# A change to a kernel

A Trainium2 kernel in raw Bass. Each change is traced through the code before it is run; then its result is given, and at the end why.

## The inputs

From the reference program:

~~~python
D_MODEL = 1024
BATCH = 1
SEQ = 256
DEPTH = 1
ATT_HEADS = 8
HEAD_DIM = 64
ATT_WIDTH = ATT_HEADS * HEAD_DIM
CONV_GROUPS = 8
CONV_WIDTH = D_MODEL - ATT_WIDTH
CONV_K = 3
FFN_CONV_K = 3
D_FF = 2816
Q_BLOCK = 128
RMS_EPS = 1e-6
IN_COLS = 3 * ATT_WIDTH + 3 * CONV_WIDTH + 2 * D_MODEL
IN_SPLITS = (ATT_WIDTH, 2 * ATT_WIDTH, 3 * ATT_WIDTH,
             3 * ATT_WIDTH + CONV_WIDTH, 3 * ATT_WIDTH + 2 * CONV_WIDTH,
             3 * ATT_WIDTH + 3 * CONV_WIDTH, 3 * ATT_WIDTH + 3 * CONV_WIDTH + D_MODEL)
GDN_HEADS = 8
GDN_DK = 128
GDN_DV = 128
GDN_CONV = 4
GDN_CHUNK = 64
FOX_HEADS = 8
FOX_DH = 128
FOX_BLOCK = 128
D_FF_2 = 4 * D_MODEL
EPS = 1e-6
GDN_QK_W = GDN_HEADS * GDN_DK
GDN_V_W = GDN_HEADS * GDN_DV
FOX_W = FOX_HEADS * FOX_DH
IN_SPLITS_2 = (GDN_QK_W, GDN_QK_W, GDN_V_W, GDN_V_W, GDN_HEADS, GDN_HEADS,
             FOX_W, FOX_W, FOX_W, FOX_HEADS, D_MODEL, D_MODEL)
N_IN = sum(IN_SPLITS_2)
_drawn_inputs = setup_inputs
def setup_inputs(seed=0):
    out = dict(first_inputs(seed))
    for name, value in second_inputs(seed + 1).items():
        if name != "x":
            out[name + "_2"] = value
    return out
def setup_inputs(seed=0):
    import zlib
    import numpy as np
    out = dict(_drawn_inputs(seed))
    spreads = {}
    factors = {'norm_mix_g_2': 7.848,
     'gdn_norm_g_2': 8.0,
     'fox_q_norm_g_2': 21.394,
     'fox_k_norm_g_2': 8.0,
     'norm_mlp_g_2': 16.811}
    for name, (base, spread) in spreads.items():
        noise = np.random.default_rng([zlib.crc32(name.encode()), seed]).standard_normal(out[name].shape)
        drawn = base * np.exp(spread * noise) if base else spread * noise
        out[name] = __import__('jax').numpy.asarray(drawn.astype(out[name].dtype))
    for name, factor in factors.items():
        out[name] = (out[name] * factor).astype(out[name].dtype)
    return out
~~~

## The kernel

This version passes the check below. Parts that the changes do not touch are left out, as marked.

~~~python
from contextlib import ExitStack
import concourse.bass as bass
from concourse import mybir
F32 = mybir.dt.float32
F32R = mybir.dt.float32r
ALU = mybir.AluOpType
ACT = mybir.ActivationFunctionType
AX = mybir.AxisListType.X
P = 128
T = 256
D = 1024
DC = D // P
NH = 8
# ... lines 14 to 17 left out
NEG = -1e30
KB = 1024
NRAW = 3
NW = 3
AHEAD = 2
MAIN = 3
class Queue:
    def __init__(self, sem, in_turn=False):
# ... lines 26 to 32 stand in the diff
                continue
            sem, v = t
            if self.seen.get(sem.name, 0) < v:
                self.seen[sem.name] = v
                self.prog.append(lambda e, s=sem, v=v: e.wait_ge(s, v))
    def do(self, fn, *toks, sig=True):
        self.wait(toks)
        if self.in_turn and self.n:
            self.wait([self.now()])
        if not sig:
            self.prog.append(fn)
            return None
        self.n += 1
        self.prog.append(lambda e, s=self.sem: fn(e).then_inc(s, 1))
        return (self.sem, self.n)
# ... lines 48 to 52 left out
def two_blocks(nc, x, norm_mix_pre, w_in, conv_mix_w, w_att_branch, w_conv_branch, w_out, norm_mix_post,
# ... lines 54 to 57 left out
    with ctx:
        base = 16640
# ... lines 60 to 71 left out
        RAW = [fixed(f"raw{i}", [P, 8, 256]) for i in range(NRAW)]
        WH = [fixed(f"wh{i}", [P, 8, 256], F32R) for i in range(NW)]
        WL = [fixed(f"wl{i}", [P, 8, 256], F32R) for i in range(NW)]
        XH = fixed("xh", [P, 8, T], F32R)
        XL = fixed("xl", [P, 8, T], F32R)
        XRES = fixed("xres", [P, 2, D])
        XS = fixed("xs", [P, 2, D])
        FG = fixed("fg", [P, 2, D])
        GP = fixed("gp", [P, D])
        ident = fixed("ident", [P, P])
        ones = fixed("ones", [P, P])
        TRI = fixed("tri", [P, P])
# ... lines 84 to 91 left out
        COLS = fixed("cols", [P, 276])
        ss = fixed("ss", [P, 4])
        rs = fixed("rs", [P, 4])
        npow = fixed("npow", [P, 16])
# ... lines 96 to 98 left out
        DEC = fixed("dec", [P, 4, 8])
        CG = {"mix": 0, "ffn": 8, "mix2": 16, "mlp2": 24, "cmix": 32, "gn": 44, "fq": 45, "fk": 46,
              "cfa": 47, "cfg": 113, "gdn": 179}
        R0 = off["p"]
        assert base + R0 + 80 * KB <= nc.sbuf_usable_end, (base + R0 + 80 * KB, nc.sbuf_usable_end)
        def reg(name, shape, kb, dt=F32):
            return at(name, shape, R0 + kb * KB, dt)
# ... lines 106 to 112 stand in the diff
        def tr(o, i, *toks, sig=False):
            return pe.do(lambda e: e.transpose(o, i, ident[:]), *toks, sig=sig)
        def afn(o, i, f, *toks, **kw):
            return act.do(lambda e: e.activation(o, i, f, **kw), *toks)
        def tt(q, o, a, b, op, *toks):
            return q.do(lambda e: e.tensor_tensor(o, a, b, op), *toks)
        def ts(q, o, a, s1, s2, op0, op1, *toks):
            if op1 is None:
                return q.do(lambda e: e.tensor_scalar(o, a, s1, None, op0), *toks)
            return q.do(lambda e: e.tensor_scalar(o, a, s1, s2, op0, op1), *toks)
        def stt(o, a, s, b, op0, op1, *toks):
            return dve.do(lambda e: e.scalar_tensor_tensor(o, a, s, b, op0, op1), *toks)
# ... lines 125 to 128 left out
        n_dma = [0]
        def load(q, dst, src):
            s = sem(f"ld{n_dma[0]}")
            n_dma[0] += 1
            q.prog.append(lambda e: e.dma_start(dst, src).then_inc(s, 16))
# ... lines 134 to 143 stand in the diff
        chunks = "a (c p) -> (a c) p"
        row(R1[0:8, :], norm_mix_pre.rearrange(chunks, p=P))
        row(R1[8:16, :], norm_ffn_pre.rearrange(chunks, p=P))
        row(R1[16:24, :], norm_mix_g_2.rearrange(chunks, p=P))
        row(R1[24:32, :], norm_mlp_g_2.rearrange(chunks, p=P))
        row(R1[32:44, :], conv_mix_w[0].rearrange(chunks, p=P))
        row(R1[44:45, :], gdn_norm_g_2)
        row(R1[45:46, :], fox_q_norm_g_2)
        row(R1[46:47, :], fox_k_norm_g_2)
        for k in range(3):
            row(R2[22 * k:22 * k + 22, :], conv_ffn_w[0, k:k + 1, 0:DFF1].rearrange(chunks, p=P))
            row(R3[22 * k:22 * k + 22, :], conv_ffn_w[0, k:k + 1, DFF1:2 * DFF1].rearrange(chunks, p=P))
        row(R4[0:96, :], gdn_conv_w_2[0].rearrange(chunks, p=P))
        hb_in = [load(act, hb[:, i, :], v[0].partition_broadcast(P))
                 for i, v in enumerate((gdn_dt_bias_2, gdn_a_log_2, fox_f_bias_2))]
        def setm(ap, v, *toks):
            return pool.do(lambda e: e.memset(ap, v), *toks)
        def sel(ap, cmp, fill, base_, pattern, cm, *toks):
            return pool.do(lambda e: e.affine_select(out=ap, in_=ap, compare_op=cmp, fill=fill, base=base_,
                                                     pattern=pattern, channel_multiplier=cm), *toks)
        k = setm(ident[:], 0.0)
        c_id = sel(ident[:], ALU.not_equal, 1.0, 0, [[-1, P]], 1, k)
        c_np = setm(npow[:], -0.5)
        c_on = setm(ones[:], 1.0)
        k = setm(TRI[:], 1.0)
        c_tri = sel(TRI[:], ALU.is_ge, 0.0, 0, [[-1, P]], 1, k)
        late = []
        def late_constants():
            k = setm(UF[:], 1.0)
            late.append(sel(UF[:], ALU.is_ge, 0.0, 0, [[1, P]], -1, k))
            for m, cmp, b_, st, cm in ((UI, ALU.is_ge, 0, 1, -1), (USM, ALU.is_gt, 0, 1, -1), (UL, ALU.is_gt, 0, -1, 1)):
# ... lines 175 to 178 left out
                else:
                    late.append(setm(m[64:128, 0:64], 0.0, k))
            k = setm(ONEB[:], 0.0)
            late.append(setm(ONEB[0:64, 0, :], 1.0, k))
            late.append(setm(ONEB[64:128, 1, :], 1.0, k))
            k = setm(MK3[:], 0.0)
            for b in (0, 256):
                late.append(sel(MK3[:, b:b + 128], ALU.is_ge, NEG, 0, [[-1, P]], 1, k))
            k = setm(ML[:], 0.0)
            for i, b in enumerate((2, 4, 8, 16, 32)):
                nb = P // (2 * b)
                v = ML[:, i, :].rearrange("p (n z b) -> p n z b", z=2, b=b)[:, :, 0, :]
                k2 = setm(v, -1.0, k)
                k2 = sel(v, ALU.is_ge, 0.0, -b, [[-2 * b, nb], [0, b]], 1, k2)
                late.append(sel(v, ALU.is_ge, 0.0, 2 * b - 1, [[2 * b, nb], [0, b]], -1, k2))
            k = setm(M1T[:], 0.0)
            v = M1T[:].rearrange("p (n z) -> p n z", z=2)[:, :, 1]
            late.append(sel(v, ALU.not_equal, -1.0, 0, [[-2, 64]], 1, k))
        raw_sem = [sem(f"rw{i}") for i in range(NRAW)]
        raw_cnt = [0] * NRAW
        raw_free = [[] for _ in range(NRAW)]
        w_free = [[] for _ in range(NW)]
# ... lines 201 to 207 stand in the diff
            sp.wait(raw_free[s])
            raw_cnt[s] += 16
            dst, src = RAW[s][:, 0:u["kc"], :], u["src"]
            sp.prog.append(lambda e: e.dma_start(dst, src).then_inc(raw_sem[s], 16))
            u["raw"] = (raw_sem[s], raw_cnt[s])
        def do_prep(i):
            u = units[i]
            s, w, kc = i % NRAW, i % NW, u["kc"]
            u["ready"] = []
            half = (kc + 1) // 2
            for a, b in ((0, half), (half, kc)):
                h = afn(WH[w][:, a:b, :], RAW[s][:, a:b, :], ACT.Copy, u["raw"], w_free[w])
# ... lines 220 to 235 stand in the diff
        def run_units():
            for i, u in enumerate(units):
                while state["load"] < min(len(units), i + AHEAD + NRAW):
                    if state["load"] - state["prep"] >= NRAW:
                        break
                    do_load(state["load"])
                    state["load"] += 1
                while state["prep"] < min(len(units), i + AHEAD + 1):
# ... lines 244 to 251 left out
                if u["before"]:
                    u["before"]()
                w, kc, k0 = i % NW, u["kc"], u["k0"]
                bk = state["bank"] % MAIN
                if u["first"]:
                    pe.wait(bank_free[bk])
                whole = u["first"] and u["last"]
                tok = None
# ... lines 260 to 267 stand in the diff
                            wh, wl = wh[:, c * P:(c + 1) * P], wl[:, c * P:(c + 1) * P]
                            trio = ((wh, xh), (wh, xl), (wl, xh))
                        else:
                            xh, xl = xh[:, c * P:(c + 1) * P], xl[:, c * P:(c + 1) * P]
                            trio = ((xh, wh), (xh, wl), (xl, wh))
                        for j, (l, r) in enumerate(trio):
# ... lines 274 to 310 stand in the diff
        def split(hi, lo, src, toks, free=(), q=None):
# ... lines 312 to 317 stand in the diff
            return xt_tok[q]
        qT = reg("qT", [P, 4, T], 0)
        kT = reg("kT", [P, 4, T], 4)
        vS = reg("vS", [P, 2, 512], 8)
        ccs = [reg(f"ccs{i}", [P, 2, T], 12 + 2 * i) for i in range(2)]
        pp = reg("pp", [P, 2, T], 16)
        cvy = reg("cvy", [P, 2, T], 18)
        att = [[reg(f"at{n}{i}", [P, 384], 25 + 1.5 * (2 * n + i)) for i in range(2)] for n in range(4)]
        ycH = reg("ycH", [P, 4, T], 37, F32R)
        ycL = reg("ycL", [P, 4, T], 41, F32R)
        oH = reg("oH", [P, 4, T], 45, F32R)
        oL = reg("oL", [P, 4, T], 49, F32R)
        sga = reg("sga", [P, 8, T], 53)
# ... lines 331 to 356 stand in the diff
                                                  ACT.Copy, scale=scale), t)
                tk[key, i] = k
                return [k]
            return evac
        for i in range(2):
            unit(w_cols(w, 0, 8, A0 + 256 * i), 8, "B", XH, XL, xt_of, keep(qT, "q", i, 0.125))
        for i in range(2):
            unit(w_cols(w, 0, 8, A1 + 256 * i), 8, "B", XH, XL, xt_of, keep(kT, "k", i))
        for i in range(2):
            def v_evac(ps, t, i=i):
                k = afn(vS[:, :, 256 * i:256 * i + 256], ps[:].rearrange("p (a n) -> p a n", a=2), ACT.Copy, t)
                tk["v", i] = k
                return [k]
            unit(w_cols(w, 0, 8, A2 + 256 * i), 8, "A", XH, XL, xt_of, v_evac)
        def cc_evac(ps, t):
            k = afn(ccs[0][:].rearrange("p c t -> p (c t)"), ps[:], ACT.Copy, t, tk.get("pp"))
            tk["cc"] = k
            return [k]
        def cx_evac(i):
            def evac(ps, t):
                c0 = CG["cmix"]
# ... lines 378 to 466 stand in the diff
            unit(w_cols(w, 0, 8, C2 + 256 * i), 8, "B", XH, XL, xt_of, cx_evac(i))
            unit(w_cols(w, 0, 8, C0 + 256 * i), 8, "B", XH, XL, xt_of, cb_evac(i))
        def gate_evac(dst, key, i, f=ACT.Sigmoid):
            def evac(ps, t):
                k = afn(dst, ps[:].rearrange("p (c t) -> p c t", c=2), f, t, tk.get(("free", key, i)))
                tk[key, i] = k
# ... lines 473 to 479 stand in the diff
                       sgc[i % 2][:].rearrange("p c t -> p (c t)"), ALU.mult, t, tk["gc", i])
                tk["free", "gc", i + 2] = k
                tk["mc", i] = k
                return [k]
# ... lines 484 to 495 stand in the diff
                sl = slice(2 * i, 2 * i + 2)
                m = mt[i % 2]
                if i == 0:
# ... lines 499 to 515 stand in the diff
            def evac(ps, t):
                qs = []
                for a in range(2):
                    qs.append(afn(FG[:, a, 256 * i:256 * i + 256], ps[:, a * 256:(a + 1) * 256], ACT.Square, t,
                                  tk.get("fg_free"), accum_out=gv_[:, 11, a, i:i + 1]))
                g = GP[:, 256 * i:256 * i + 256]
                k = tt(dve, FG[:, :, 256 * i:256 * i + 256], ps[:].rearrange("p (a n) -> p a n", a=2), mid(g, 2), ALU.mult,
                       qs, tk[gtok])
                tk[key, i] = [qs, k]
                return [k]
            return evac
        def post_norm(key):
            al = [tk[key, i] for i in range(4)]
            r = [dve.do(lambda e, a=a: e.tensor_reduce(ss[:, a:a + 1], gv_[:, 11, a, 0:4], AX, ALU.add), al)
                 for a in range(2)]
            k = ts(pool, rs[:, 0:2], ss[:, 0:2], 1.0 / D, 1e-6, ALU.mult, ALU.add, r)
            k = tt(pool, rs[:, 2:4], rs[:, 0:2], npow[:, 0:2], ALU.pow, k)
            return [stt(XRES[:, a, :], FG[:, a, :], rs[:, 2 + a:3 + a], XRES[:, a, :], ALU.mult, ALU.add, k, al)
                    for a in range(2)]
        tk["g_post"] = load(sp, GP[:], norm_mix_post[0].partition_broadcast(P))
        for i in range(4):
            unit(w_cols(w_out[0], 0, 8, 256 * i), 8, "A", XH, XL, m_of, post_evac(i, "po", "g_post"))
        fH = reg("fH", [P, FC1, T], 0, F32R)
        fL = reg("fL", [P, FC1, T], 22, F32R)
        ya = [reg(f"ya{i}", [P, 2, T], 44 + 2 * i) for i in range(2)]
        yg = [reg(f"yg{i}", [P, 2, T], 48 + 2 * i) for i in range(2)]
        f_tok = [None] * FC2
        def second_norm():
# ... lines 544 to 547 left out
            sp.wait(k)
# ... lines 549 to 552 left out
        def conv_evac(dst, cbase, nch, taps, c0, key, fin):
            def evac(ps, t):
                ys = []
                for j in range(2):
                    def wc(n, c=c0 + j):
                        return COLS[:, cbase + nch * n + c:cbase + nch * n + c + 1]
                    ys.append(afn(dst[:, j, :], ps[:, j * 256:(j + 1) * 256], ACT.Identity, t, tk.get(("free", key)),
                                  tk.get("ffn_f"), scale=wc(taps - 1)))
                done = []
                for j in range(2):
                    def wc(n, c=c0 + j):
                        return COLS[:, cbase + nch * n + c:cbase + nch * n + c + 1]
                    y = ys
                    for d in range(1, taps):
                        y = stt(dst[:, j, d:T], ps[:, j * 256:j * 256 + T - d], wc(taps - 1 - d), dst[:, j, d:T], ALU.mult,
                                ALU.add, y)
                    done.append(y)
                fin(done)
                return [y]
            return evac
        for i in range(FC1 // 2):
            def fin_a(done, i=i):
# ... lines 575 to 586 stand in the diff
            unit(w_cols(w_up[0], 0, 8, DFF1 + 256 * i), 8, "B", XH, XL, xt_of,
                 (lambda ps, t, i=i, f=fin_g: conv_evac(yg[i % 2], CG["cfg"], FC1, 3, 2 * i, ("x", i), f)(ps, [t, tk.get(("free", "yg", i))])))
        def f_of(q):
            return f_tok[q]
        for i in range(4):
            for n, (r0, kc) in enumerate(((0, 8), (8, 8), (16, 6))):
                unit(w_cols(w_down[0], r0 * P, kc, 256 * i), kc, "A", fH, fL, f_of, post_evac(i, "po2", "g_post2"),
                     k0=r0, first=n == 0, last_=n == 2)
# ... lines 595 to 599 left out
        fv = reg("fv", [P, 2, D], 40)
# ... lines 601 to 620 left out
        def third_norm():
# ... lines 622 to 626 left out
            sp.wait(tk["b2"])
# ... lines 628 to 632 left out
        def softplus(dst, src, tmp, toks, sign=1.0):
# ... lines 634 to 638 left out
        def small_side():
            b = 3
            ps = PS[b]
            pe.wait(bank_free[b])
# ... lines 643 to 686 left out
            pe.wait([g, late, bank_free[b]])
            for a in range(2):
                mm(ps5[:, 8 * a:8 * a + 8], UI[:], G_g[:, a, :], True, True, loose=True)
                mm(ps5[:, 16 + 8 * a:24 + 8 * a], UL[:], G_g[:, a, :], True, True, loose=True)
                for c in range(2):
                    n = 2 * a + c
                    t = mm(ps5[:, 32 + 8 * n:40 + 8 * n], ONEB[:, c, :], G_g[:, a, :], True, True,
                           sig=a == 1 and c == 1, loose=True)
            v2 = "p (a h) -> p a h"
            k = dve.do(lambda e: e.tensor_copy(G_G, ps5[:, 0:16].rearrange(v2, a=2)), t, g)
            k0 = afn(G_eG, G_G, ACT.Exp, k)
            k1 = afn(G_dec, ps5[:, 16:32].rearrange(v2, a=2), ACT.Exp, k)
            k2 = afn(DEC[:], ps5[:, 32:64].rearrange("p (a h) -> p a h", a=4), ACT.Exp, k, tk["b2"])
# ... lines 700 to 720 left out
        def head_sq(src, i, key, toks):
# ... lines 722 to 724 left out
            pe.wait(bank_free[b])
# ... lines 726 to 747 left out
        def bcast(col2, bank, toks, colof=None):
# ... lines 749 to 776 left out
        def fox_attention():
            st = {}
            def scores(h):
                b = 3 + h % 2
                S = PS[b]
                i = h % 2
                cr = tt(pool, CR[i][:], CX[:], HM[:, h:h + 1].broadcast_to([64, T]), ALU.mult, tk["CX"], tk["HM"],
                        st.get(("s", h - 2)))
                pe.wait([tk["fq", h], tk["fk", h], bank_free[b], tk["CL"]])
                mm(S[:, 0:128], fq[:, h, 0:128], fk[:, h, 0:128], True, False, loose=True)
                mm(S[:, 0:128], CL[:, 0:128], CR[i][:, 0:128], False, True, cr, loose=True)
                mm(S[:, 128:384], fq[:, h, 128:256], fk[:, h, :], True, False, loose=True)
                t = mm(S[:, 128:384], CL[:, 128:256], CR[i][:], False, True, sig=True, loose=True)
                st["s", h] = t
                s = sS[i]
                k = tt(dve, s[:], S[:, 0:384], MK3[:], ALU.add, t, st.get(("p", h - 2)))
                bank_free[b] = [k]
                m0 = stt2[:, 6, 2 * i:2 * i + 2]
                l0 = stt2[:, 7, 2 * i:2 * i + 2]
                ks = []
                for n, (u, v) in enumerate(((0, 128), (128, 384))):
                    r = dve.do(lambda e, n=n, u=u, v=v: e.tensor_reduce(m0[:, n:n + 1], s[:, u:v], AX, ALU.max, negate=True), k,
                               st.get(("n", h - 2)))
                    ks.append(afn(s[:, u:v], s[:, u:v], ACT.Exp, r, bias=m0[:, n:n + 1], accum_out=l0[:, n:n + 1]))
                r = dve.do(lambda e: e.reciprocal(l0, l0), ks)
                ns = [ts(dve, s[:, u:v], s[:, u:v], l0[:, n:n + 1], None, ALU.mult, None, r)
                      for n, (u, v) in enumerate(((0, 128), (128, 384)))]
                st["n", h] = ns
# ... lines 805 to 813 left out
            def values(h):
                i, b = h % 2, 6
                O = PS[b]
                mm(O[:, 0:256], fv[:, 0, h * P:(h + 1) * P], sT[i][:, 0:256], True, False, st["t", h], tk["fv", h // 2],
                   bank_free[b], loose=True)
                t = mm(O[:, 128:256], fv[:, 1, h * P:(h + 1) * P], sT[i][:, 256:384], False, True, sig=True, loose=True)
                st["o", h] = t
                s = split(obH[:, h, :], obL[:, h, :], O[:, 0:256], [t], tk["b2"])
                bank_free[b] = s
                tk["ob", h] = s
# ... lines 824 to 921 left out
        def prologue(a, g, al, f0):
# ... lines 923 to 930 left out
            pe.wait([al[h, n] for h in hs for n in range(4)])
# ... lines 932 to 981 left out
        def scan():
# ... lines 983 to 988 left out
            for c in range(4):
# ... lines 990 to 992 left out
                for g in range(2):
                    hs = range(4 * g, 4 * g + 4)
# ... lines 995 to 999 left out
                    for j, h in enumerate(hs):
                        mm(PS[bQ][rows_, j * P:(j + 1) * P], qd[:, h, cols_], Scur[:, h, :], j == 0, False, bank_free[bQ],
                           loose=True)
# ... lines 1003 to 1011 left out
                for g in range(2):
                    hs = range(4 * g, 4 * g + 4)
                    hsl = slice(4 * g, 4 * g + 4)
                    bQ, bS = 5 + g, 3 + g
                    pe.wait([st["kv", g], tokP["att", a, g], tokP["kd", a, g]])
# ... lines 1017 to 1024 left out
                    for j, h in enumerate(hs):
                        t = mm(PS[bQ][rows_, j * P:(j + 1) * P], gq[rows_, h, cols_], VN[rows_, h, :], False, j == 3,
                               sig=j == 3, loose=True)
                    st["vn", g] = t
                    st["r", g] = t
                    k = afn(oSv[rows_, a, hsl, :], PS[bQ][rows_, :].rearrange("p (h d) -> p h d", h=4), ACT.Copy, t, ends)
# ... lines 1031 to 1033 left out
                yield
# ... lines 1035 to 1037 left out
            ks = []
            for a in range(2):
                for h in range(NH):
                    ks.append(afn(jk[:, h, :], oSv[:, a, h, :], ACT.Square, alls, st.get(("sn", 0)), st.get(("sn", 1)),
                                  ks[-1:], accum_out=os_[:, a, h:h + 1]))
            k = ts(pool, os_, os_, 1.0 / 128, 1e-6, ALU.mult, ALU.add, ks)
            k = tt(pool, gv_[:, 8, :, :], os_, npow[:].rearrange("p (a h) -> p a h", a=2), ALU.pow, k)
            yield
# ... lines 1046 to 1052 stand in the diff
                    for a in range(2):
                        h = 2 * i + j
                        t = tr(PS[b][:, j * 256 + a * P:j * 256 + (a + 1) * P], oSv[:, a, h, :], sc, bank_free[b],
                               sig=j == 1 and a == 1)
                tmp = VN[:].rearrange("p h d -> p (h d)")[:, (i % 2) * 512:(i % 2) * 512 + 512]
                zz = gz[:, 2 * i:2 * i + 2, :].rearrange("p c t -> p (c t)")
                k = stt(tmp, PS[b][:], COLS[:, CG["gn"]:CG["gn"] + 1], zz, ALU.mult, ALU.mult, t, tk["gz", i],
                        st.get(("oa", i - 2)), st["vn", 0], st["vn", 1])
                bank_free[b] = [k]
                s = split(XH[:, 2 * i:2 * i + 2, :].rearrange("p c t -> p (c t)"),
                          XL[:, 2 * i:2 * i + 2, :].rearrange("p c t -> p (c t)"), tmp, [k], [tk["xt2"]])
                st["oa", i] = s
                tk["oa", 2 * i] = tk["oa", 2 * i + 1] = s
                if i % 2:
                    yield
        def ob_of(q):
            return tk["ob", q]
        def yb_evac(i):
            def evac(ps, t):
# ... lines 1072 to 1077 left out
        def start_gdn():
            drain()
# ... lines 1080 to 1088 left out
        for i in range(4):
            unit(w_cols(w2, 0, 8, GTB + 256 * i), 8, "B", XH, XL, xt_of, gate_evac(sgb[i % 2][:], "gb", i),
                 before=start_gdn if i == 0 else None)
# ... lines 1092 to 1103 left out
        def end_gdn():
            tk["xt2"] = pe.now()
            drain()
            tk["gdn_end"] = fence()
        def ya_evac(i):
            def evac(ps, t):
                sl = slice(2 * i, 2 * i + 2)
# ... lines 1111 to 1113 left out
                k2 = tt(pool, v, v, mbv[:, sl, :], ALU.add, k, tk["mb", i])
# ... lines 1115 to 1118 left out
        for i in range(4):
            unit(w_cols(w_proj_gdn_2[0], 0, 8, 256 * i), 8, "B", XH, XL, oa_of, ya_evac(i),
                 before=end_gdn if i == 0 else None)
# ... lines 1122 to 1124 left out
        def wo2_evac(i):
            def evac(ps, t):
                v = XRES[:, :, 256 * i:256 * i + 256]
                k = tt(dve, v, v, ps[:].rearrange("p (a n) -> p a n", a=2), ALU.add, t)
                res[i] = k
                return [k]
            return evac
        for i in range(4):
            unit(w_cols(w_out_2[0], 0, 8, 256 * i), 8, "A", mH, mL, m2_of, wo2_evac(i))
        f2H = reg("f2H", [P, FC2, T], 0, F32R)
        f2L = reg("f2L", [P, FC2, T], 32, F32R)
        rr = [reg(f"rr{i}", [P, 2, T], 64 + 2 * i) for i in range(3)]
        f2_tok = [None] * FC2
        def fourth_norm():
            xt_read["t"] = [pe.now()]
            xs_free["t"] = [tk["m2"], pool.now()]
            xr = [res[i] for i in range(4)]
            norm_to_xt(CG["mlp2"], [xr, xr])
            tk["f2"] = fence()
        def up2_evac(i):
            def evac(ps, t):
                r = rr[i % 3]
# ... lines 1147 to 1156 stand in the diff
            unit(w_cols(w_up_2[0], 0, 8, 256 * i), 8, "B", XH, XL, xt_of, up2_evac(i),
                 before=fourth_norm if i == 0 else None)
        def f2_of(q):
            return f2_tok[q]
        outs = []
        ov = out[0].rearrange("(a p) n -> p a n", p=P)
        s_out = sem("s_out")
        def fin_evac(i):
            def evac(ps, t):
                v = XRES[:, :, 256 * i:256 * i + 256]
                k = tt(dve, v, v, ps[:].rearrange("p (a n) -> p a n", a=2), ALU.add, t)
                outs.append((i, k))
                return [k]
            return evac
        for i in range(4):
            for n in range(4):
                unit(w_cols(w_down_2[0], n * 8 * P, 8, 256 * i), 8, "A", f2H, f2L, f2_of, fin_evac(i), k0=8 * n,
                     first=n == 0, last_=n == 3)
        run_units()
        for i, k in outs:
            sp.wait([k])
            sp.prog.append(lambda e, i=i: e.dma_start(ov[:, :, 256 * i:256 * i + 256],
                                                      XRES[:, :, 256 * i:256 * i + 256]).then_inc(s_out, 16))
        sp.prog.append(lambda e: e.wait_ge(s_out, 64))
# ... lines 1181 to 1190 left out
def kernel(**inputs):
# ... lines 1192 to 1196 left out
    for name in _INS:
        a = _np.ascontiguousarray(inputs[name])
        arrays[f"in_{name}"] = a
        args.append(nc.dram_tensor(f"in_{name}", a.shape, mybir.dt.from_np(a.dtype), kind="ExternalInput").ap())
    args.append(nc.dram_tensor("out_0", (1, T, D), F32, kind="ExternalOutput").ap())
# ... lines 1202 to 1204 left out
~~~

## The check

Each version is built for the chip and then run in the instruction-level simulator with its race detector on. The run must end, and the outputs must be finite and agree with the reference within bounds. A version can fail by a data race, a semaphore race, a deadlock, NaN or inf, wrong values, a read of memory that it has not written, or a refusal by the build. The simulator fills memory that was never written with NaN and refuses most reads of bytes that still belong to an earlier tile.

## Change 1, to the kernel above

~~~diff
--- before.py
+++ after.py
@@ -26,7 +26,7 @@
         self.sem, self.n, self.seen, self.prog, self.in_turn = sem, 0, {}, [], in_turn
     def wait(self, toks):
         for t in toks:
-            if t is None:
+            if not t:
                 continue
             if isinstance(t, list) or not isinstance(t[1], int):
                 self.wait(t)
@@ -106,7 +106,32 @@
         PS = [ctx.enter_context(nc.psum_tensor(f"ps{i}", [P, 512], F32)) for i in range(8)]
         pe, act, dve, pool, sp = (Queue(sem(f"s_{n}"), n == "pool") for n in ("pe", "act", "dve", "pool", "sp"))
         engines = (pe, act, dve, pool)
+        later, side = [], []
+        def defer(n, fn):
+            later.append([n, fn])
+        def run_later():
+            for d in [d for d in later if d[0] <= 0]:
+                later.remove(d)
+                d[1]()
+        def flush():
+            while later:
+                m = min(d[0] for d in later)
+                for d in later:
+                    d[0] -= m
+                run_later()
+        def tick():
+            for d in later:
+                d[0] -= 1
+            run_later()
+            for g in list(side):
+                if next(g, "end") == "end":
+                    side.remove(g)
+        def drain():
+            while side:
+                tick()
+            flush()
         def fence():
+            flush()
             return [q.now() for q in engines]
         def mm(o, l, r, start, stop, *toks, sig=False, loose=False):
             return pe.do(lambda e: e.matmul(o, l, r, start=start, stop=stop, skip_group_check=loose), *toks, sig=sig)
@@ -134,10 +159,10 @@
             return (s, 16)
         xv = x[0].rearrange("(a p) n -> p a n", p=P)
         x_in = [load(sp, XRES[:, a, :], xv[:, a, :]) for a in range(2)]
-        R1 = reg("r1", [P, P], 0)
-        R2 = reg("r2", [P, P], 0.5)
-        R3 = reg("r3", [P, P], 1)
-        R4 = reg("r4", [P, P], 1.5)
+        R1 = reg("r1", [P, P], 76)
+        R2 = reg("r2", [P, P], 76.5)
+        R3 = reg("r3", [P, P], 77)
+        R4 = reg("r4", [P, P], 77.5)
         rows = []
         def row(dst, src):
             rows.append(load(act, dst, src))
@@ -201,7 +226,6 @@
         bank_free = {i: [] for i in range(8)}
         units = []
         state = {"load": 0, "prep": 0, "bank": 0}
-        side = []
         def do_load(i):
             u = units[i]
             s = i % NRAW
@@ -220,16 +244,6 @@
                 lo = tt(dve, WL[w][:, a:b, :], RAW[s][:, a:b, :], WH[w][:, a:b, :].bitcast(F32), ALU.subtract, h, w_free[w])
                 u["ready"] += [(h, lo)] * (b - a)
             raw_free[s] = [lo]
-        def tick():
-            while side:
-                try:
-                    next(side[0])
-                    return
-                except StopIteration:
-                    side.pop(0)
-        def drain():
-            while side:
-                tick()
         def unit(src, kc, mode, xh, xl, xtok, evac, k0=0, first=True, last_=True, before=None):
             units.append(dict(src=src, kc=kc, mode=mode, xh=xh, xl=xl, xtok=xtok, evac=evac, k0=k0, first=first,
                               last=last_, before=before))
@@ -260,8 +274,9 @@
                 for c in range(2):
                     o = PS[bk][:, c * 256:(c + 1) * 256]
                     for q in range(kc):
-                        xt = u["xtok"]
-                        pe.wait([u["ready"][q], xt(k0 + q) if callable(xt) else xt])
+                        while u["xtok"](k0 + q) is None:
+                            tick()
+                        pe.wait([u["ready"][q], u["xtok"](k0 + q)])
                         xh, xl = u["xh"][:, k0 + q, :], u["xl"][:, k0 + q, :]
                         wh, wl = WH[w][:, q, :], WL[w][:, q, :]
                         if u["mode"] == "B":
@@ -274,37 +289,38 @@
                             st = j == 0 and q == 0 and (u["first"] and (whole or c == 0))
                             end = j == 2 and q == kc - 1 and u["last"]
                             tok = mm(o, l, r, st, end, sig=(j == 2 and q == kc - 1), loose=not whole)
-                    tick()
+                        if q % 2:
+                            tick()
                 w_free[w] = [tok]
                 if u["last"]:
                     bank_free[bk] = u["evac"](PS[bk], tok)
                     state["bank"] += 1
         xt_tok = [None] * 8
         xt_read = {"t": []}
-        def norm_to_xt(gcol, xtoks):
+        def norm_to_xt(gcol, xtoks, gtok=()):
+            sc = [None, None]
             sq = [afn(XS[:, a, :], XRES[:, a, :], ACT.Square, xtoks[a], xs_free["t"], accum_out=ss[:, a:a + 1])
                   for a in range(2)]
-            k = ts(pool, rs[:, 0:2], ss[:, 0:2], 1.0 / D, 1e-6, ALU.mult, ALU.add, sq)
-            k = tt(pool, rs[:, 2:4], rs[:, 0:2], npow[:, 0:2], ALU.pow, k, c_np)
-            sc = [ts(dve, XS[:, a, :], XRES[:, a, :], rs[:, 2 + a:3 + a], None, ALU.mult, None, k, sq) for a in range(2)]
+            for a in range(2):
+                k = ts(pool, rs[:, a:a + 1], ss[:, a:a + 1], 1.0 / D, 1e-6, ALU.mult, ALU.add, sq[a])
+                k = tt(pool, rs[:, 2 + a:3 + a], rs[:, a:a + 1], npow[:, 0:1], ALU.pow, k, c_np)
+                sc[a] = ts(dve, XS[:, a, :], XRES[:, a, :], rs[:, 2 + a:3 + a], None, ALU.mult, None, k, sq[a])
             free = xt_read["t"]
+            turned = {}
+            for a in range(2):
+                for c in range(8):
+                    b, j = 3 + c // 2, c % 2
+                    t = tr(PS[b][:, j * 256 + a * P:j * 256 + (a + 1) * P], XS[:, a, c * P:(c + 1) * P],
+                           sc[a], c_id, bank_free[b], sig=a == 1)
+                    turned[c] = t
             for g in range(4):
                 b = 3 + g
-                for j in range(2):
-                    for a in range(2):
-                        c = 2 * g + j
-                        t = tr(PS[b][:, j * 256 + a * P:j * 256 + (a + 1) * P], XS[:, a, c * P:(c + 1) * P],
-                               sc[a], c_id, bank_free[b], sig=(j == 1 and a == 1))
-                hs = []
-                for j in range(2):
-                    c = 2 * g + j
-                    hs.append(afn(XH[:, c, :], PS[b][:, j * 256:(j + 1) * 256], ACT.Identity, t, free,
-                                  scale=COLS[:, gcol + c:gcol + c + 1]))
-                for j in range(2):
-                    c = 2 * g + j
-                    lo = stt(XL[:, c, :], PS[b][:, j * 256:(j + 1) * 256], COLS[:, gcol + c:gcol + c + 1],
-                             XH[:, c, :].bitcast(F32), ALU.mult, ALU.subtract, hs, free)
-                    xt_tok[c] = [hs[j], lo]
+                hs = [afn(XH[:, c, :], PS[b][:, (c % 2) * 256:(c % 2 + 1) * 256], ACT.Identity, turned[c], free, gtok,
+                          scale=COLS[:, gcol + c:gcol + c + 1]) for c in (2 * g, 2 * g + 1)]
+                for c in (2 * g, 2 * g + 1):
+                    lo = stt(XL[:, c, :], PS[b][:, (c % 2) * 256:(c % 2 + 1) * 256], COLS[:, gcol + c:gcol + c + 1],
+                             XH[:, c, :].bitcast(F32), ALU.mult, ALU.subtract, hs[c % 2], free)
+                    xt_tok[c] = [hs[c % 2], lo]
                 bank_free[b] = [lo]
             xs_free["t"] = [t]
         xs_free = {"t": []}
@@ -312,6 +328,9 @@
             h = afn(hi, src, ACT.Copy, list(toks), list(free))
             l = tt(q or dve, lo, src, hi.bitcast(F32), ALU.subtract, h, list(free))
             return [h, l]
+        def split_later(hi, lo, src, toks, free, got):
+            h = afn(hi, src, ACT.Copy, list(toks), list(free))
+            defer(2, lambda: got([h, tt(dve, lo, src, hi.bitcast(F32), ALU.subtract, h, list(free))]))
         def w_cols(w, r0, kc, c0, n=256):
             return w[r0:r0 + kc * P, c0:c0 + n].rearrange("(k p) n -> p k n", p=P)
         def xt_of(q):
@@ -331,26 +350,30 @@
         sgc = [reg(f"sgc{i}", [P, 2, T], 61 + 2 * i) for i in range(2)]
         mcv = reg("mcv", [P, 8, T], 65)
         mt = [reg(f"mt{i}", [P, 2, T], 73 + 2 * i) for i in range(2)]
+        def gains():
+            t = pe.do(lambda e: e.transpose(PS[7][:, 0:8], R1[0:8, :], ident[0:8, 0:8]), rows[0], c_id)
+            k = dve.do(lambda e: e.tensor_copy(COLS[:, 0:8], PS[7][:, 0:8]), t)
+            bank_free[7] = [k]
+            return k
         def head_rows():
-            t = None
+            yield
+            t = bank_free[7]
             for src, n, c in ((R1, 47, 0), (R2, 66, 47), (R3, 66, 113), (R4, 96, 179)):
                 t = pe.do(lambda e, src=src, n=n, c=c: e.transpose(PS[7][:, c:c + n], src[0:n, :], ident[0:n, 0:n]),
-                          rows, c_id)
-                bank_free[7] = [t]
-            t = dve.do(lambda e: e.tensor_copy(COLS[:, 0:275], PS[7][:, 0:275]), t)
+                          rows, t)
+            yield
+            t = dve.do(lambda e: e.tensor_copy(COLS[:, 8:275], PS[7][:, 8:275]), t)
             bank_free[7] = [t]
-            return t
+            tk["cols"] = t
+        tk = {}
         act.prog.append(lambda e: e.preload_act_table_set("natural_log_exp_and_others"))
-        c_cols = head_rows()
-        act.wait([c_cols])
-        dve.wait([c_cols])
-        norm_to_xt(CG["mix"], x_in)
+        norm_to_xt(CG["mix"], x_in, gains())
+        side.append(head_rows())
         late_constants()
         w = w_in[0]
         A0, A1, A2 = 0, 512, 1024
         C0, C1, C2 = 1536, 2048, 2560
         GA, GC = 3072, 4096
-        tk = {}
         def keep(dst, key, i, scale=1.0):
             def evac(ps, t):
                 k = act.do(lambda e: e.activation(dst[:, 2 * i:2 * i + 2, :].rearrange("p c t -> p (c t)"), ps[:],
@@ -378,89 +401,88 @@
                 k = tt(dve, pp[:].rearrange("p c t -> p (c t)"), ps[:], ccs[0][:].rearrange("p c t -> p (c t)"),
                        ALU.mult, t, tk["cc"], tk.get("cvy"))
                 tk["pp"] = k
-                done = []
-                for j in range(2):
-                    c = 2 * i + j
-                    def wc(n):
-                        return COLS[:, c0 + 4 * n + c:c0 + 4 * n + c + 1]
-                    y = afn(cvy[:, j, :], pp[:, j, :], ACT.Identity, k, tk.get("yc"), scale=wc(2))
-                    y = stt(cvy[:, j, 1:T], pp[:, j, 0:T - 1], wc(1), cvy[:, j, 1:T], ALU.mult, ALU.add, y)
-                    y = stt(cvy[:, j, 2:T], pp[:, j, 0:T - 2], wc(0), cvy[:, j, 2:T], ALU.mult, ALU.add, y)
-                    done.append(y)
-                tk["cvy"] = done
+                def wc(j, n):
+                    c = c0 + 4 * n + 2 * i + j
+                    return COLS[:, c:c + 1]
+                ys = [afn(cvy[:, j, :], pp[:, j, :], ACT.Identity, k, tk.get("yc"), tk["cols"], scale=wc(j, 2))
+                      for j in range(2)]
+                def rest():
+                    tk["cvy"] = []
+                    for j in range(2):
+                        y = stt(cvy[:, j, 1:T], pp[:, j, 0:T - 1], wc(j, 1), cvy[:, j, 1:T], ALU.mult, ALU.add, ys[j])
+                        y = stt(cvy[:, j, 2:T], pp[:, j, 0:T - 2], wc(j, 0), cvy[:, j, 2:T], ALU.mult, ALU.add, y)
+                        tk["cvy"].append(y)
+                    tk["pp"] = y
+                defer(2, rest)
                 return [k]
             return evac
         def cb_evac(i):
             def evac(ps, t):
                 k = tt(dve, cvy[:].rearrange("p c t -> p (c t)"), ps[:], cvy[:].rearrange("p c t -> p (c t)"), ALU.mult,
                        t, tk["cvy"])
-                s = split(ycH[:, 2 * i:2 * i + 2, :], ycL[:, 2 * i:2 * i + 2, :], cvy[:], [k])
-                tk["yc"] = s
-                tk["ycT", 2 * i] = tk["ycT", 2 * i + 1] = s
-                return [k]
-            return evac
-        def attention():
-            zb, cb_, ob = (3, 4), (5, 6), 7
-            st = {}
+                def got(s):
+                    tk["yc"] = s
+                    tk["ycT", 2 * i] = tk["ycT", 2 * i + 1] = s
+                split_later(ycH[:, 2 * i:2 * i + 2, :], ycL[:, 2 * i:2 * i + 2, :], cvy[:], [k], (), got)
+                return [k]
+            return evac
+        def attention(e_):
+            zs, e, s_, d = (att[n][e_] for n in range(4))
+            bz, bc = 3 + 2 * e_, 4 + 2 * e_
+            z, C = PS[bz], PS[bc]
             def diag(ap):
                 return ap[:].rearrange("p (b t) -> p b t", b=3)[:, 0::2, :]
-            def scores(h):
-                c, o, z = h // 2, 64 * (h % 2), PS[zb[h % 2]]
-                zs, e, s_, d = (att[n][h % 2] for n in range(4))
+            k_o = None
+            for h in range(e_, NH, 2):
+                c, o = h // 2, 64 * e_
                 kk, qq = kT[o:o + 64, c, :], qT[o:o + 64, c, :]
-                mm(z[:, 0:256], kk[:, 0:P], qq, True, True, tk["q", c // 2], tk["k", c // 2], bank_free[zb[h % 2]])
+                while ("k", c // 2) not in tk:
+                    yield
+                mm(z[:, 0:256], kk[:, 0:P], qq, True, True, tk["q", c // 2], tk["k", c // 2], bank_free[bz])
                 t = mm(z[:, 256:384], kk[:, P:T], qq[:, P:T], True, True, sig=True)
-                prev = st.get(("w", h - 2), [])
-                z0 = afn(zs[:], z[:, 0:384], ACT.Copy, t, prev)
-                a = afn(e[:], zs[:], ACT.Abs, z0, st.get(("sp", h - 2), []))
+                yield
+                z0 = afn(zs[:], z[:, 0:384], ACT.Copy, t)
+                bank_free[bz] = [z0]
+                a = afn(e[:], zs[:], ACT.Abs, z0)
                 a = afn(e[:], e[:], ACT.Exp, a, scale=-1.0)
                 a = afn(e[:], e[:], ACT.Ln, a, bias=1.0)
-                k = stt(s_[:], zs[:], 0.0, e[:], ALU.max, ALU.add, a, z0, st.get(("c", h - 2), []))
-                st["sp", h] = [k]
+                yield
+                yield
+                k = stt(s_[:], zs[:], 0.0, e[:], ALU.max, ALU.add, a, z0)
                 v = diag(s_)
-                st["s", h] = pool.do(lambda en: en.affine_select(
+                ks = pool.do(lambda en: en.affine_select(
                     out=v, in_=v, compare_op=ALU.is_gt, fill=0.0, base=0, pattern=[[0, 2], [1, P]],
                     channel_multiplier=-1), k)
-                bank_free[zb[h % 2]] = [z0]
-                st["z0", h] = z0
-            def sums(h):
-                b = cb_[h % 2]
-                C = PS[b]
-                zs, e, s_, d = (att[n][h % 2] for n in range(4))
-                mm(C[:, 0:256], TRI[:], s_[:, 0:256], True, False, st["s", h], c_tri, bank_free[b], loose=True)
+                yield
+                yield
+                mm(C[:, 0:256], TRI[:], s_[:, 0:256], True, False, ks, c_tri, bank_free[bc], loose=True)
                 mm(C[:, 128:256], ones[:], s_[:, 256:384], False, True, c_on, loose=True)
                 t = mm(C[:, 256:384], TRI[:], s_[:, 256:384], True, True, sig=True, loose=True)
-                st["c", h] = [t]
-                k = tt(dve, d[:], zs[:], C[:, 0:384], ALU.subtract, t, st["z0", h], st.get(("o", h - 2), []))
-                bank_free[b] = [k]
-                v = diag(d)
-                st["w", h] = [k]
+                yield
+                k = tt(dve, d[:], zs[:], C[:, 0:384], ALU.subtract, t, z0, k_o)
+                bank_free[bc] = [k]
+                w_ = diag(d)
                 k = pool.do(lambda en: en.affine_select(
-                    out=v, in_=v, compare_op=ALU.is_gt, fill=NEG, base=0, pattern=[[0, 2], [1, P]],
+                    out=w_, in_=w_, compare_op=ALU.is_gt, fill=NEG, base=0, pattern=[[0, 2], [1, P]],
                     channel_multiplier=-1), k)
-                st["e", h] = afn(d[:], d[:], ACT.Exp, k)
-            def values(h):
-                c, o = h // 2, 64 * (h % 2)
-                d = att[3][h % 2]
-                O = PS[ob]
-                mm(O[o:o + 64, 0:256], vS[:, 0, h * 64:(h + 1) * 64], d[:, 0:256], True, False, st["e", h],
-                   tk["v", h // 4], bank_free[ob] if h % 2 == 0 else [], loose=True)
-                t = mm(O[o:o + 64, 128:256], vS[:, 1, h * 64:(h + 1) * 64], d[:, 256:384], False, True, sig=True, loose=True)
-                st["o", h] = [t]
-                if h % 2:
-                    s = split(oH[:, c, :], oL[:, c, :], O[:, 0:256], [t])
-                    bank_free[ob] = s
-                    tk["oT", c] = s
-            for n in range(NH + 2):
-                if n < NH:
-                    scores(n)
-                if 1 <= n <= NH:
-                    sums(n - 1)
-                if n >= 2:
-                    values(n - 2)
-                yield
+                yield
+                yield
+                k = afn(d[:], d[:], ACT.Exp, k)
+                yield
+                while ("v", h // 4) not in tk:
+                    yield
+                mm(z[o:o + 64, 0:256], vS[:, 0, h * 64:(h + 1) * 64], d[:, 0:256], True, False, k, tk["v", h // 4],
+                   bank_free[bz], loose=True)
+                k_o = mm(z[o:o + 64, 128:256], vS[:, 1, h * 64:(h + 1) * 64], d[:, 256:384], False, True, sig=True,
+                         loose=True)
+                yield
+                hh = afn(oH[o:o + 64, c, :], z[o:o + 64, 0:256], ACT.Copy, k_o)
+                yield
+                ll = tt(dve, oL[o:o + 64, c, :], z[o:o + 64, 0:256], oH[o:o + 64, c, :].bitcast(F32), ALU.subtract, hh)
+                bank_free[bz] = [hh, ll]
+                tk["oT", h] = [hh, ll]
         def start_attention():
-            side.append(attention())
+            side.extend(attention(e_) for e_ in range(2))
         for i in range(2):
             unit(w_cols(w, 0, 8, C1 + 256 * i), 8, "B", XH, XL, xt_of, cc_evac,
                  before=start_attention if i == 0 else None)
@@ -473,7 +495,7 @@
                 return [k]
             return evac
         def yc_of(q):
-            return tk["ycT", q]
+            return tk.get(("ycT", q))
         def ycv_evac(i):
             def evac(ps, t):
                 k = tt(dve, mcv[:, 2 * i:2 * i + 2, :].rearrange("p c t -> p (c t)"), ps[:],
@@ -484,12 +506,14 @@
             return evac
         for i in range(4):
             unit(w_cols(w, 0, 8, GC + 256 * i), 8, "B", XH, XL, xt_of, gate_evac(sgc[i % 2][:], "gc", i),
-                 before=drain if i == 0 else None)
+                 before=None)
             unit(w_cols(w_conv_branch[0], 0, 4, 256 * i), 4, "B", ycH, ycL, yc_of, ycv_evac(i))
         for i in range(4):
             unit(w_cols(w, 0, 8, GA + 256 * i), 8, "B", XH, XL, xt_of, gate_evac(sga[:, 2 * i:2 * i + 2, :], "ga", i))
         def o_of(q):
-            return tk["oT", q]
+            if ("oT", 2 * q) in tk and ("oT", 2 * q + 1) in tk:
+                return [tk["oT", 2 * q], tk["oT", 2 * q + 1]]
+            return None
         m_tok = [None] * 8
         def yat_evac(i):
             def evac(ps, t):
@@ -499,17 +523,19 @@
                     xt_read["t"] = [tk["xt_done"]]
                 k = tt(dve, m[:].rearrange("p c t -> p (c t)"), ps[:], sga[:, sl, :].rearrange("p c t -> p (c t)"),
                        ALU.mult, t, tk["ga", i], tk.get(("mt", i - 2)))
-                k2 = tt(pool, m[:], m[:], mcv[:, sl, :], ALU.add, k, tk["mc", i])
-                s = split(XH[:, sl, :], XL[:, sl, :], m[:], [k2], xt_read["t"])
-                tk["mt", i] = s
-                m_tok[2 * i] = m_tok[2 * i + 1] = s
-                return [k]
-            return evac
-        def mark_xt():
+                k2 = tt(dve, m[:], m[:], mcv[:, sl, :], ALU.add, k, tk["mc", i])
+                def got(s):
+                    tk["mt", i] = s
+                    m_tok[2 * i] = m_tok[2 * i + 1] = s
+                split_later(XH[:, sl, :], XL[:, sl, :], m[:], [k2], xt_read["t"], got)
+                return [k]
+            return evac
+        def y_att_start():
             tk["xt_done"] = pe.now()
+            drain()
         for i in range(4):
             unit(w_cols(w_att_branch[0], 0, 4, 256 * i), 4, "B", oH, oL, o_of, yat_evac(i),
-                 before=mark_xt if i == 0 else None)
+                 before=y_att_start if i == 0 else None)
         def m_of(q):
             return m_tok[q]
         def post_evac(i, key, gtok):
@@ -575,12 +601,16 @@
                 tk["ya", i] = done
             def fin_g(done, i=i):
                 s = i % 2
-                k = afn(yg[s][:], yg[s][:], ACT.Gelu_apprx_tanh, done)
-                k = tt(pool, ya[s][:], ya[s][:], yg[s][:], ALU.mult, k, tk["ya", i])
-                r = split(fH[:, 2 * i:2 * i + 2, :], fL[:, 2 * i:2 * i + 2, :], ya[s][:], [k], tk["ffn_f"])
-                tk["free", "ya", i + 2] = r
-                tk["free", "yg", i + 2] = k
-                f_tok[2 * i] = f_tok[2 * i + 1] = r
+                def got(r):
+                    tk["free", "ya", i + 2] = r
+                    f_tok[2 * i] = f_tok[2 * i + 1] = r
+                def product():
+                    k = afn(yg[s][:], yg[s][:], ACT.Gelu_apprx_tanh, done)
+                    k = tt(pool, ya[s][:], ya[s][:], yg[s][:], ALU.mult, k, tk["ya", i])
+                    tk["free", "yg", i + 2] = k
+                    defer(3, lambda: split_later(fH[:, 2 * i:2 * i + 2, :], fL[:, 2 * i:2 * i + 2, :], ya[s][:], [k],
+                                                 tk["ffn_f"], got))
+                defer(2, product)
             unit(w_cols(w_up[0], 0, 8, 256 * i), 8, "B", XH, XL, xt_of,
                  (lambda ps, t, i=i, f=fin_a: conv_evac(ya[i % 2], CG["cfa"], FC1, 3, 2 * i, ("x", i), f)(ps, [t, tk.get(("free", "ya", i))])),
                  before=second_norm if i == 0 else None)
@@ -1046,7 +1076,8 @@
             sc = []
             for a in range(2):
                 sc.append(tt(dve, oSv[:, a, :, :], oSv[:, a, :, :], last(gv_[:, 8, a, :], P), ALU.mult, k))
-            tk["o_sc"] = sc
+            while "xt2" not in tk:
+                yield
             for i in range(4):
                 b = 3 + i
                 for j in range(2):
@@ -1147,10 +1178,12 @@
                 k = afn(r[:].rearrange("p c t -> p (c t)"), ps[:], ACT.Relu, t, tk.get(("rr", i - 3)), tk["f2"])
                 k2 = afn(f2H[:, 2 * i:2 * i + 2, :], r[:], ACT.Square, k, tk["f2"])
                 k3 = tt(pool, r[:], r[:], r[:], ALU.mult, k2)
-                l = tt(dve, f2L[:, 2 * i:2 * i + 2, :], r[:], f2H[:, 2 * i:2 * i + 2, :].bitcast(F32), ALU.subtract, k2, k3,
-                       tk["f2"])
-                tk["rr", i] = l
-                f2_tok[2 * i] = f2_tok[2 * i + 1] = [k2, l]
+                def rest():
+                    l = tt(dve, f2L[:, 2 * i:2 * i + 2, :], r[:], f2H[:, 2 * i:2 * i + 2, :].bitcast(F32), ALU.subtract,
+                           k2, k3, tk["f2"])
+                    tk["rr", i] = l
+                    f2_tok[2 * i] = f2_tok[2 * i + 1] = [k2, l]
+                defer(4, rest)
                 return [k]
             return evac
         for i in range(FC2 // 2):
~~~

### Trace

1. Hunks in order.
- `wait`: `if not t` also skips empty lists and tuples.
- `later`, `side`, `defer`, `tick`, `drain`, `flush`: build-time scheduling. `tick` now advances every generator.
- `R1` to `R4` move from 0..2 KiB to 76..78 KiB of the region.
- `run_units`: loops on `tick()` until `xtok` is not None, and ticks on odd `q`.
- `norm_to_xt`: per-`a` statistics, transposes reordered to `a` outer and `c` inner, tokens per `c` in `turned`; banks 3 to 6, `XH`, `XL`.
- `split_later`; `gains` and `head_rows`, bank 7 and `COLS`.
- `cx_evac`, `cb_evac`: deferred tails on `cvy`, `pp`, `ycH`, `ycL`.
- `attention(e_)`: two generators, banks 3/4 and 5/6, `att` slots by `e_`.
- `yc_of`, `o_of`, `yat_evac`, `y_att_start`, `fin_g`, `up2_evac`: deferral; the scan tail waits for `"xt2"` while building.

2. The `not t` test. A token is `(sem, n)`, a non-empty tuple, so it is never skipped. `gtok=()` would have failed on `t[1]`; it is now skipped. Closed.

3. `R1` at 76. Does `mt[1]` (75 to 77 KiB) overwrite unread rows? It is written by `yat_evac` after `t`, a PE token of a much later unit. The row transposes come earlier on PE, whose matmuls complete in program order, so that token covers them. The end, 78 KiB, lies under the asserted 80. Closed.

4. `gains` transposes `R1[0:8]` after `rows[0]`, and DVE copies into `COLS[:, 0:8]`. The first norm's ACT reads wait for that through `gtok`; the `XL` operations follow `hs`. `head_rows` rewrites `PS[7]` only after `t = bank_free[7]`, the copy token. It writes `COLS[:, 8:275]`, disjoint from 0:8. `cx_evac` passes `tk["cols"]`, set on the second resumption of the generator, at most a few ticks into the first unit (four ticks per column half with `kc` 8). Closed.

5. `norm_to_xt` statistics. For `a=0`, `rs[:,0]` and `rs[:,2]` come from `sq[0]`; for `a=1`, columns 1 and 3 from `sq[1]`. `npow[:, 0:1]` has the right shape. `XS[:, a]` is scaled after `sq[a]`. Closed.

6. `norm_to_xt` transposes. The order on PE is `a=0`, c=0..7, then `a=1`, c=0..7. With `b, j = 3 + c // 2, c % 2`, c=0 and c=1 share bank 3. Column ranges of bank 3: c=0,a=0 is 0:128; c=1,a=0 is 256:384; c=0,a=1 is 128:256, signalled as `turned[0]`; c=1,a=1 is 384:512, signalled as `turned[1]`.
The first evacuation is `afn(XH[:, 0, :], PS[3][:, 0:256], ..., turned[0], free, gtok)`. It needs only `turned[0]`. The very next PE instruction writes `PS[3][:, 384:512]`.
Does anything order that write before the ACT read? `free` is `xt_read["t"]`, empty on the first call. `gtok` is the `gains` copy, which precedes every norm transpose. PE itself waits on `sc[1]`, `c_id` and `bank_free[3]`, all met before its `a=1` sequence. No wait on either side joins the read to `turned[1]`.
The removed code signalled only at `j == 1 and a == 1`, so ACT saw the whole bank finished. That protection left with the tokens per `c`. The columns are disjoint, but the Trainium skill's PSUM page says that a TensorE write and a ScalarE read of one bank and quadrant at once is a collision even with disjoint columns. The transpose writes all 128 partitions, so all four quadrants match.

7. Same function, c=1 of the group. `lo` for c=0 is `stt(XL[:, 0, :], PS[3][:, 0:256], ..., hs[c % 2], free)`, now waiting on `hs[0]` alone. ACT's next instruction, `hs[1]`, reads `PS[3][:, 256:512]`. DVE and ACT may then read bank 3 together; the old `hs` list made DVE wait for both. The same PSUM page counts read against read between these two engines as a collision. A middle group, g=2 (bank 5, c=4 and 5), and the last, g=3 (bank 6, c=6 and 7), have the same shape. For g=3 ACT usually arrives late enough that `turned[7]` is already met, yet no token requires it, and the ACT/DVE pair remains in every group. An overlap in time is likely for the read pair: DVE is released by `hs[0]` just as ACT begins `hs[1]`.

8. `attention(e_)`. Is bank 3 read while rewritten? Scores wait on `bank_free[bz]`; `z0` is the only reader; the values matmul waits for `bank_free[bz] = [z0]`; then `hh` on ACT, and `ll` waits `hh`. Next head: `[hh, ll]`. Bank `bc` is read by the `d` subtraction alone. `zs` is rewritten after scores that follow `ll`, later on DVE than the reader. `d` waits `k_o`. The streams use separate banks, slots and partition halves of `oH`. Closed: here ACT and DVE are kept apart, unlike step 7.

9. Deferred tails. `cx_evac`'s `rest` runs two ticks later, within the next unit's eight, before `cb_evac` reads `tk["cvy"]`. `got` sets `tk["yc"]` long before `cvy` is rewritten. `fin_g` chains 2, 3 and 2 ticks; `f_of` returns None until done, and the loop ticks. `up2_evac`'s `rr` returns after three units, far beyond four ticks. Closed.

10. Building cannot loop at `y_att_start`: the attention generators wait on `k` and `v` keys set by earlier evacuations, so `drain` ends. For the scan tail, `end_gdn` sets `tk["xt2"]` before `drain`. The lines of `start_gdn` that append generators are left out, so whether formerly sequential ones now interleave is undecided.

11. Weighing: the deferrals and new attention close. Steps 6 and 7 give unordered accesses to one PSUM bank by PE and ACT and by ACT and DVE, in the first norm, before any unit. Values would be finite and the disjoint columns correct, so the failure would come from the race check. The forecast is a data race of the bank-conflict kind; the remaining doubt is whether the detector counts disjoint columns of a bank.

Verdict before the run: it fails with a data race (chance of passing: 20 in 100).

### Result

The version failed with a data race.

~~~text
PsumBankConflict: PSUM bank conflict (core 0): Activation READ(ps3) and the earlier PE WRITE(ps3) both use PSUM bank 3, partitions 0-31, and nothing orders them: the earlier instruction is PE instruction #11 and engine Activation is only synchronized with PE instructions through #10.
Prior Instruction I-4216 :  PE Matmult out=[dt.float32@ps3_set+384:[[512, 128], [1, 128]]] in=[dt.float32@ident_64_set:[[128, 128], [1, 128]], dt.float32@xs_61_set+1152:[[2048, 128], [1, 128]]] start_tensor_calc=True stop_tensor_calc=True is_transpose=True tile_size=(128, 128) tile_position=(0, 0)  update:S[s_pe]++1
Current Instruction I-506 : ACT Activation wait:S[s_dve]>=1 out=[dt.float32r@xh_58_set:[[2048, 128], [1, 256]]] in=[dt.float32@ps3_set:[[512, 128], [1, 256]], 0, dt.float32@cols_75_set:[[276, 128], [1, 1]], 0] func=ActivationFunctionType.Identity  update:S[s_act]++1
~~~

## Trying a fix

Step 6 found it: counting the gains transpose as PE #1 and a=0 as #2 to #9, turned[0] is #10 and turned[1] is #11, writing ps3+384. ACT's I-506 reads ps3 columns 0:256, synchronized only through #10. Step 7's ACT/DVE read pair needs the same ordering cure.

~~~diff
--- before.py
+++ after.py
@@ -316,9 +316,9 @@
             for g in range(4):
                 b = 3 + g
-                hs = [afn(XH[:, c, :], PS[b][:, (c % 2) * 256:(c % 2 + 1) * 256], ACT.Identity, turned[c], free, gtok,
+                hs = [afn(XH[:, c, :], PS[b][:, (c % 2) * 256:(c % 2 + 1) * 256], ACT.Identity, turned[2 * g + 1], free, gtok,
                           scale=COLS[:, gcol + c:gcol + c + 1]) for c in (2 * g, 2 * g + 1)]
                 for c in (2 * g, 2 * g + 1):
                     lo = stt(XL[:, c, :], PS[b][:, (c % 2) * 256:(c % 2 + 1) * 256], COLS[:, gcol + c:gcol + c + 1],
-                             XH[:, c, :].bitcast(F32), ALU.mult, ALU.subtract, hs[c % 2], free)
+                             XH[:, c, :].bitcast(F32), ALU.mult, ALU.subtract, hs, free)
                     xt_tok[c] = [hs[c % 2], lo]
                 bank_free[b] = [lo]
~~~

turned[2 * g + 1] is the last write to each bank, so both ACT reads follow all four transposes, and hs holds DVE until both ACT reads end. No wait points backwards and no space is added. The reorder and per-row statistics stay. The main doubt is that tick now advances all generators, and the left-out start_gdn may interleave parts that share banks. Chance of passing: 72 in 100.

The patched version passed the check.

The run confirms that the patched version passes the check, though it was not run on a chip. The patch cures the fault: both ACT reads now follow the bank's last transpose, and DVE follows both ACT reads. It gives up their overlap within a bank and keeps the reorder and the per-row statistics. The `hs` edit was not tested alone. The forecast's doubt about `start_gdn` was a guess at left-out lines; the pass shows only that the check accepts them.

## Why change 1 failed

The deciding rule is per bank and quadrant: a TensorE write and a ScalarE read of one bank and quadrant at the same time collide even at disjoint columns, by the Trainium skill's PSUM page. Before the change, one signal after a bank's last transpose and the whole `hs` list kept the engines apart. A run on the chip can go wrong whenever the accesses overlap in time: the page reports an error and wrong data for colliding reads.

The trace in hindsight. The forecast was right. Step 6 decided it, naming the very pair that the message reports.

Step 7's "ACT usually arrives late enough" is a guess about timing, as is its "likely" overlap. The hazard that it found, DVE and ACT reading one bank together, is not named by the message, and no run tested it alone.

The result settles step 11's doubt: the detector does count disjoint columns of one bank.

To carry over. When transposes sharing a PSUM bank are reordered or their completion tokens made finer than a bank, check that each read by another engine is ordered, before or after, against every TensorE write to the same bank and quadrant, and that reads of it by two engines are ordered against each other, even at disjoint columns. Waiting for the bank's last write, as the patch does, is one way to order the reads against the writes.
